# A change to a kernel

A Trainium2 kernel in Tile. Each change is traced through the code before it is run; then its result is given, and at the end why.

## The inputs

From the reference program:

~~~python
D_MODEL = 2048
BATCH = 1
SEQ = 256
DEPTH = 1
N_META = 16
HEAD_DIM = 64
RWKV_HEADS = 16
RWKV_WIDTH = RWKV_HEADS * HEAD_DIM
FOX_HEADS = 16
FOX_WIDTH = FOX_HEADS * HEAD_DIM
DECAY_LORA = 96
AAA_LORA = 96
GATE_LORA = 256
D_FF = -(-8 * D_MODEL // (3 * 256)) * 256
Q_BLOCK = 128
RMS_EPS = 1e-6
GN_EPS = 64e-5
ATTN_SCALE = HEAD_DIM ** -0.5
RWKV_SPLITS = (RWKV_WIDTH, 2 * RWKV_WIDTH, 3 * RWKV_WIDTH,
               3 * RWKV_WIDTH + DECAY_LORA, 3 * RWKV_WIDTH + DECAY_LORA + AAA_LORA)
RWKV_COLS = 3 * RWKV_WIDTH + DECAY_LORA + AAA_LORA + GATE_LORA
FOX_SPLITS = (FOX_WIDTH, 2 * FOX_WIDTH, 3 * FOX_WIDTH)
FOX_COLS = 3 * FOX_WIDTH + FOX_HEADS
N_IN = RWKV_COLS + FOX_COLS + 2 * D_MODEL
F32 = jnp.float32
HYENA_WIDTH = 1024
CONV_WIDTH = 3
FILTER_EMB_DIM = 33
FILTER_HIDDEN = 64
DECAY_TARGET = 1e-2
FAST_DECAY_PCT = 0.3
SLOW_DECAY_PCT = 1.5
DECAY_SHIFT = 0.05
N_HEADS = 8
QK_NOPE_DIM = 128
QK_ROPE_DIM = 64
V_HEAD_DIM = 128
Q_LORA_RANK = 512
def setup_inputs(seed=0):
    out = dict(first_inputs(seed))
    for name, value in second_inputs(seed + 1).items():
        if name != "x":
            out[name + "_2"] = value
    return out
def setup_inputs(seed=0):
    import zlib
    import numpy as np
    out = dict(_drawn_inputs(seed))
    spreads = {}
    factors = {'rwkv_w2': 4.346,
     'rwkv_a0': 2.86,
     'rwkv_k_k': 20.358,
     'rwkv_gn_b': 6.341,
     'fox_q_norm_g': 5.404,
     'fox_k_norm_g': 3.992,
     'hyena_conv_b_2': 3.141,
     'filt_b1_2': 3.743,
     'filt_b2_2': 3.249,
     'ffn_conv_b_2': 5.384,
     'rwkv_gn_w': 2.736,
     'q_norm_gain_2': 2.67}
    for name, (base, spread) in spreads.items():
        noise = np.random.default_rng([zlib.crc32(name.encode()), seed]).standard_normal(out[name].shape)
        drawn = base * np.exp(spread * noise) if base else spread * noise
        out[name] = __import__('jax').numpy.asarray(drawn.astype(out[name].dtype))
    for name, factor in factors.items():
        out[name] = (out[name] * factor).astype(out[name].dtype)
    return out
~~~

## The kernel

This version passes the check below. Parts that the changes do not touch are left out, as marked.

~~~python
import math
from contextlib import ExitStack
import numpy as np
import concourse.bacc as bacc
import concourse.bass as bass
import concourse.tile as tile
from concourse import mybir
from concourse.bass_utils import run_bass_kernel_spmd
F32 = mybir.dt.float32
F32R = mybir.dt.float32r
AF = mybir.ActivationFunctionType
ALU = mybir.AluOpType
AX = mybir.AxisListType
PSUM = bass.MemoryType.PSUM
P = 128
D = 2048
KT = D // P
S = 256
NM = 16
T = S + NM
PAD = 48
L = PAD + T
NC5 = L // 64
HID = 5632
HT = HID // P
C0 = math.exp(-0.5)
BIG = 1e30
PIECE = 8
ROOM = PIECE * (P + 16)
# ... lines 30 to 38 left out
    at, pos = {}, 0
    for n, w in names:
        at[n] = (pos, w)
        pos += w
    return at, pos
COLS, NCOLS = col_layout()
GATES_PER_PAIR = (2, 0, 2, 3, 3, 2, 2, 2, 0)
def in_order():
    out = [("wf", 0), ("ad", 0), ("gd", 0), ("gd", 1)]
    g = 0
    for j in range(9):
        if j < 8:
            out += [("k", j), ("v", j), ("r", j)]
        if j:
            out += [("fk", j - 1), ("fq", j - 1), ("fv", j - 1)]
        for _ in range(GATES_PER_PAIR[j]):
            out.append(("g", g))
            g += 1
    return out + [("g", i) for i in range(g, 32)]
def layout(names):
    at, pos = {}, 0
    for n, w in names:
        at[n] = (pos, w)
        pos += w
    return at, pos
CON, NCON = layout([("ident", 128), ("ones", 128), ("bo", 128), ("i64", 64), ("z30", 30), ("eps", 2)])
CRW, NCRW = layout([("gmask", 128), ("lev", 5 * 64), ("scan", L)])
CFX, NCFX = layout([("caus", 2 * T)])
CML, NCML = layout([("perm", 128), ("cos", S), ("sin", S)])
CHY, NCHY = layout([("dft", 2 * 512), ("idft", 4 * S)])
CFI, NCFI = layout([("zpos", S), ("win", 2 * 1024)])
def shape_constants():
    p = np.arange(P)
    half = p // 64
    def pack(at, n, **vs):
        c = np.zeros((P, n), np.float32)
        for k, v in vs.items():
            s, w = at[k]
            c[:, s : s + w] = np.asarray(v, np.float32).reshape(P, w)
        return c
    z30 = np.zeros((P, 30))
    z30[p, 14 + half] = 1.0
    con = pack(CON, NCON, ident=np.eye(P), ones=np.ones((P, P)),
               bo=half[:, None] == half[None, :], i64=np.concatenate([np.eye(64)] * 2), z30=z30,
               eps=np.tile([[1e-6, 64e-5]], (P, 1)))
# ... lines 84 to 88 left out
    sc = np.ones((P, L))
# ... lines 90 to 98 left out
    cml = pack(CML, NCML, perm=pm, cos=np.concatenate([co] * 4), sin=np.concatenate([-si, si] * 2))
# ... lines 100 to 122 left out
class Builder:
    def __init__(self, nc, tc, a, o, upto, ctx):
        self.nc, self.tc, self.a, self.o, self.upto, self.ctx = nc, tc, a, o, upto, ctx
        self.n = 0
        self.nbank = 0
        self.banks = "dabc"
        self.pending = {}
    def pool(self, ctx, name, bufs=1, space=None, side=None, reuse="tile"):
        kw = {"reuse_waits": reuse}
        if space is not None:
            kw["space"] = space
        if side is not None:
            kw["side"] = side
        return ctx.enter_context(self.tc.tile_pool(name=name, bufs=bufs, **kw))
    def tl(self, pool, shape, tag, dt=F32, bufs=None):
        self.n += 1
        kw = {} if bufs is None else {"bufs": bufs}
        return pool.tile(list(shape), dt, tag=tag, name=f"{tag}_{self.n}", **kw)
    def ps(self, tag, shape=(P, 512)):
        self.n += 1
        return self.psum[tag].tile([P, 512], F32, tag=tag, name=f"ps{tag}_{self.n}")
    def col(self, n, i=0):
        s, w = COLS[n]
        assert i < w
        return self.cols[:, s + i : s + i + 1]
    def con(self, n, rows=P):
        s, w = CON[n]
        return self.cons[:rows, s : s + w]
    def dump(self, name, ap):
        if name in self.o:
            self.nc.sync.dma_start(out=self.o[name], in_=ap)
    def split(self, src, hi, lo):
        self.nc.scalar.copy(hi, src)
        self.nc.vector.tensor_tensor(out=lo, in0=src, in1=hi.bitcast(F32), op=ALU.subtract)
    def weights(self, src, kt, pools=None, size=PIECE, tag="w", off=0, pitch=P):
        nc = self.nc
        praw, phi, plo = pools or (self.wraw, self.whi, self.wlo)
        w = self.tl(praw, [P, size, P], "wr")
        if pools:
            wh, wl = (self.tl(p, [P, size, P], tag + q, F32R) for p, q in ((phi, "h"), (plo, "l")))
        else:
            wh, wl = (self.tl(p, [P, ROOM], tag + q, F32R) for p, q in ((phi, "h"), (plo, "l")))
            at = 0 if pitch > P else off
            wh, wl = (x[:, at : at + size * pitch].rearrange("p (k c) -> p k c", k=size) for x in (wh, wl))
            wh, wl = (x[:, :, off - at : off - at + P] for x in (wh, wl))
        with self.tc.high_priority(offset=2000):
            nc.sync.dma_start(out=w[:, :kt], in_=src)
            self.split(w[:, :kt], wh[:, :kt], wl[:, :kt])
        return wh, wl
    def mm3(self, out, wh, wl, xh, xl, start, stop):
        nc = self.nc
        nc.tensor.matmul(out, lhsT=wh, rhs=xh, start=start, stop=False)
        nc.tensor.matmul(out, lhsT=wl, rhs=xh, start=False, stop=False)
        nc.tensor.matmul(out, lhsT=wh, rhs=xl, start=False, stop=stop)
    def stream(self, name, off=0, away=(), pitch=P):
        w = self.a[name]
        for i in range(w.shape[0]):
            o = off(i) if callable(off) else off
            wh, wl = self.weights(w[i], PIECE, off=(o + 16) % 64 if i in away else o, pitch=pitch)
            for k in range(PIECE):
                yield wh[:, k], wl[:, k]
    def dense(self, out, st, kt, xh, xl, tok):
        for k in range(kt):
            wh, wl = next(st)
            self.mm3(out, wh, wl, xh[:, k, tok], xl[:, k, tok], k == 0, k == kt - 1)
    def group(self, out, st, kt, xh, xl, toks, bring):
        for k in range(kt):
            bring(k)
            for ps, tok in zip(out, toks):
                wh, wl = next(st)
                self.mm3(ps, wh, wl, xh[:, k, tok], xl[:, k, tok], k == 0, k == kt - 1)
    def bank(self):
        self.nbank += 1
        return self.ps(self.banks[self.nbank % len(self.banks)])[:, :S]
    def gained(self, src, gain, hi, lo):
        self.last = self.nc.scalar.activation(out=hi, in_=src, func=AF.Copy, scale=gain)
        self.nc.vector.scalar_tensor_tensor(out=lo, in0=src, scalar=gain, in1=hi.bitcast(F32), op0=ALU.mult, op1=ALU.subtract)
    def sumsq(self, acc, src, first):
        nc = self.nc
        if first:
            nc.scalar.activation(out=acc, in_=src, func=AF.Square)
            return
        if id(acc) in self.pending:
            nc.gpsimd.tensor_tensor(out=acc, in0=acc, in1=self.pending[id(acc)], op=ALU.add)
        sq = self.tl(self.small, [P, S], "ssq", bufs=2)
        nc.scalar.activation(out=sq, in_=src, func=AF.Square)
        self.pending[id(acc)] = sq
    def total(self, acc, n=S):
        ps = self.ps("c")[:, :n]
        last = self.pending.pop(id(acc), None)
        self.nc.tensor.matmul(ps, lhsT=self.con("ones"), rhs=acc, start=True, stop=last is None)
        if last is not None:
            self.nc.tensor.matmul(ps, lhsT=self.con("ones"), rhs=last, start=False, stop=True)
        return ps
    def squares(self, out, src):
        nc = self.nc
        def add(a, b, n):
            nc.vector.tensor_tensor(out=out[:, a : a + n], in0=out[:, a : a + n], in1=out[:, b : b + n], op=ALU.add)
        for k in range(0, KT, 4):
            nc.scalar.activation(out=out[:, k : k + 4], in_=src[:, k : k + 4], func=AF.Square)
            if k:
                add(0, k, 4)
        add(0, 2, 2)
        add(0, 1, 1)
    def headsum(self, ps, w, src, n, pool=None):
        hi, lo = (self.tl(pool or self.small, [P, L if pool is None else n], t)[:, :n] for t in ("rs_r", "rs_q"))
        hi = hi.bitcast(F32R)
        lo = lo.bitcast(F32R)
        self.split(src, hi, lo)
        self.nc.tensor.matmul(ps, lhsT=w, rhs=hi, start=True, stop=False)
        self.nc.tensor.matmul(ps, lhsT=w, rhs=lo, start=False, stop=True)
    def warm_rsqrt(self, src):
        t = self.tl(self.small, [P, 1], "warm")
        self.nc.scalar.activation(out=t, in_=src, func=AF.Abs_reciprocal_sqrt)
    def rstd(self, out, ss, n, scale, eps, floor=None, pool=None, warm=None):
        nc = self.nc
        v = self.tl(pool or self.small, [P, L if pool is None else n], "rs_v")[:, :n]
        r = self.tl(pool or self.small, [P, L if pool is None else n], "rs_r")[:, :n]
        q = self.tl(pool or self.small, [P, L if pool is None else n], "rs_q")[:, :n]
        if floor is None:
            at = (1e-6, 64e-5).index(eps)
            nc.scalar.activation(out=r, in_=ss, func=AF.Abs_reciprocal_sqrt, scale=scale, bias=self.con("eps")[:, at : at + 1])
            nc.vector.tensor_scalar(out=v, in0=ss, scalar1=scale, scalar2=eps, op0=ALU.mult, op1=ALU.add)
        else:
            nc.vector.tensor_scalar(out=v, in0=ss, scalar1=floor, scalar2=None, op0=ALU.max)
            nc.scalar.activation(out=r, in_=v, func=AF.Abs_reciprocal_sqrt)
        nc.scalar.activation(out=q, in_=r, func=AF.Square)
        for x in (r, q) if warm is not None else ():
            nc.tensor.matmul(warm, lhsT=self.con("ones"), rhs=x, start=True, stop=True)
        nc.vector.scalar_tensor_tensor(out=q, in0=q, scalar=-0.5, in1=v, op0=ALU.mult, op1=ALU.mult)
        nc.vector.scalar_tensor_tensor(out=out, in0=q, scalar=1.5, in1=r, op0=ALU.add, op1=ALU.mult)
    def run(self):
# ... lines 255 to 260 left out
        self.wraw = self.pool(ctx, "wraw", 3)
        self.whi = self.pool(ctx, "whi", 3)
# ... lines 263 to 265 left out
        self.acc = self.tl(g, [P, S], "acc")
        real = slice(NM, T)
        al = slice(0, S)
        spill = nc.dram_tensor("spill_h", (P, KT, S), F32, kind="Internal").ap()
        spill2 = nc.dram_tensor("spill_h2", (P, KT, S), F32, kind="Internal").ap()
# ... lines 271 to 344 left out
    def residual(self, i, ps, gain, xh, xl):
        h = self.h[:, i]
        self.nc.vector.tensor_tensor(out=h, in0=ps, in1=h, op=ALU.add)
        self.sumsq(self.acc, h, i == 0)
        self.gained(h, self.col(gain, i), xh[:, i], xl[:, i])
# ... lines 350 to 376 left out
        nc, w, w2 = self.nc, self.pfx, self.pfx2
        ident = self.con("ident")
        kn = self.headnorm(self.proj("fk", j, 0), 0, w, w2, "fk", self.col("kg"))
        qn = self.headnorm(self.proj("fq", j, NM), NM, w, w2, "fq", self.qgs)
        ps = self.proj("fv", j, 0)
# ... lines 382 to 384 left out
        ps = self.ps("b").rearrange("p (c x) -> p c x", c=4)
# ... lines 386 to 422 left out
    def headnorm(self, ps, t0, w, w2, tag, gain):
# ... lines 424 to 429 left out
        ps = self.ps("b")[:, :n]
# ... lines 431 to 434 left out
        return zn
    def softmax(self, sc, mx, sign, w2):
        nc = self.nc
        sm = self.tl(w2, [P, 1], "smx_s")
        nc.scalar.activation(out=sc, in_=sc, func=AF.Exp, scale=sign, bias=mx, accum_out=sm)
        nc.vector.reciprocal(out=sm, in_=sm)
        nc.vector.tensor_scalar(out=sc, in0=sc, scalar1=sm, scalar2=None, op0=ALU.mult)
    def phase_merge(self, pa, mh, ml, filters):
        nc, a = self.nc, self.a
        al = slice(0, S)
        w = self.pool(pa, "pmgy")
        w2 = self.pool(pa, "pmg", 2)
        ys = []
        for n, sp in (("ya", self.sp_ya), ("yb", self.sp_yb)):
            yh, yl = (self.tl(w, [P, 8, S], n + q, F32R) for q in "hl")
            ys.append((sp, yh, yl))
        for j, k in ((0, 2), (2, 2), (4, 2), (6, 2)):
            for sp, yh, yl in ys:
                y = self.tl(w, [P, 2, S], "yraw", bufs=2)
                with self.tc.high_priority(offset=1500):
                    nc.gpsimd.dma_start(out=y, in_=sp[j : j + k].rearrange("j p s -> p j s"))
                    self.split(y, yh[:, j : j + k], yl[:, j : j + k])
        st = self.stream("w_ab", 48)
        self.banks = "dac"
        for i in range(KT):
# ... lines 460 to 465 left out
            for q in range(2):
                ps = self.bank()
                self.dense(ps, st, 8, *ys[q][1:], al)
                nc.vector.scalar_tensor_tensor(out=g[:, q], in0=g[:, q], scalar=1.0, in1=ps, op0=ALU.add, op1=ALU.mult)
            m = self.tl(w2, [P, S], "merged")
# ... lines 471 to 477 left out
    def phase_glu(self, xh, xl, hh, hl):
        nc, a = self.nc, self.a
        al = slice(0, S)
        R = self.R[:, :S]
        with ExitStack() as c:
            w2 = self.pool(c, "pglu", 2)
            st = self.stream("w_gu", 48, (2, 6))
            for i in range(HT):
                ps = self.bank()
                self.dense(ps, st, KT, xh, xl, al)
                g = self.tl(w2, [P, S], "glu_g")
                nc.vector.tensor_tensor(out=g, in0=ps, in1=R, op=ALU.mult)
                nc.scalar.activation(out=g, in_=g, func=AF.Silu)
                ps = self.bank()
                self.dense(ps, st, KT, xh, xl, al)
                u = self.tl(w2, [P, S], "glu_u")
                nc.vector.tensor_tensor(out=u, in0=ps, in1=R, op=ALU.mult)
                nc.vector.tensor_tensor(out=u, in0=u, in1=g, op=ALU.mult)
                self.split(u, hh[:, i], hl[:, i])
    def conv3(self, ps, taps, bias, R, w2, tag):
        nc = self.nc
        p = self.tl(w2, [P, S + 2], "conv_p")
        nc.gpsimd.memset(p[:, 0:1], 0.0)
        nc.gpsimd.memset(p[:, S + 1 : S + 2], 0.0)
        nc.vector.tensor_tensor(out=p[:, 1 : S + 1], in0=ps, in1=R, op=ALU.mult)
        c = self.tl(w2, [P, S], tag, bufs=4 if tag == "hx0" else None)
        nc.vector.tensor_scalar(out=c, in0=p[:, 1 : S + 1], scalar1=taps[1], scalar2=bias, op0=ALU.mult, op1=ALU.add)
        nc.vector.scalar_tensor_tensor(out=c, in0=p[:, 0:S], scalar=taps[0], in1=c, op0=ALU.mult, op1=ALU.add)
        nc.vector.scalar_tensor_tensor(out=c, in0=p[:, 2 : S + 2], scalar=taps[2], in1=c, op0=ALU.mult, op1=ALU.add)
        return c
    def phase_mix(self, xh, xl, ys, rs):
        nc, a = self.nc, self.a
        al = slice(0, S)
        R = self.R[:, :S]
        with ExitStack() as c:
# ... lines 513 to 515 left out
            self.transforms(w, ((self.dh, self.dl, 0), (self.ih, self.il, 1024)))
            cml = self.tl(w, [P, NCML], "cml")
            nc.scalar.dma_start(out=cml, in_=a["cml"])
            cm = lambda n: cml[:, CML[n][0] : CML[n][0] + CML[n][1]]
            win2 = self.stream("w_in2", 48)
            def inproj():
                ps = self.ps("d")[:, :S]
                self.dense(ps, win2, KT, xh, xl, al)
                return ps
            def rope(out, src):
                ps = self.ps("c")[:, :S]
                nc.tensor.matmul(ps, lhsT=cm("perm"), rhs=src, start=True, stop=True)
                t = self.tl(w, [P, S], "rope_t")
                nc.vector.tensor_tensor(out=t, in0=ps, in1=cm("sin"), op=ALU.mult)
                nc.vector.tensor_tensor(out=out, in0=src, in1=cm("cos"), op=ALU.mult)
                nc.vector.tensor_tensor(out=out, in0=out, in1=t, op=ALU.add)
            accq, rq, acck = (self.tl(w, [P, S], n) for n in ("rope_t", "rq", "acch"))
            cqh, cql = (self.tl(w, [P, 4, S], n, F32R) for n in ("hyh", "hyl"))
            for i in range(4):
                t = self.tl(w2, [P, S], "yy")
                nc.vector.tensor_tensor(out=t, in0=inproj(), in1=R, op=ALU.mult)
                self.sumsq(accq, t, i == 0)
                self.gained(t, self.col("qng", i), cqh[:, i], cql[:, i])
            self.rstd(rq, self.total(accq), S, 1.0 / 512, 1e-6)
            nc.vector.tensor_scalar(out=rq, in0=rq, scalar1=192 ** -0.5, scalar2=None, op0=ALU.mult)
            ckv = self.tl(w2, [P, 2, S], "hu")
            for i in range(2):
                nc.vector.tensor_tensor(out=ckv[:, i], in0=inproj(), in1=R, op=ALU.mult)
                self.sumsq(acck, ckv[:, i], i == 0)
            self.rstd(acck, self.total(acck), S, 1.0 / 256, 1e-6)
            kvh, kvl = (self.tl(w, [P, 2, S], n, F32R) for n in ("huh", "hul"))
            for i in range(2):
                nc.vector.scalar_tensor_tensor(out=ckv[:, i], in0=ckv[:, i], scalar=self.col("kvg", i), in1=acck, op0=ALU.mult, op1=ALU.mult)
            self.split(ckv, kvh, kvl)
            kp = self.tl(w, [P, S], "mqp")
            kr = self.tl(w, [P, S], "kr")
            nc.vector.tensor_tensor(out=kp, in0=inproj(), in1=R, op=ALU.mult)
            rope(kr, kp)
            qn, kn, qr = (self.tl(w, [P, n, S], t) for n, t in ((8, "mqn"), (8, "mkn"), (4, "mqr")))
            vt = self.tl(w, [P, 2, 1024], "mvt")
            wq = self.stream("w_q2")
            for i in range(12):
                j, q = divmod(i, 3)
                ps = self.ps("b" if i % 2 else "a")[:, :S]
                self.dense(ps, wq, 4, cqh, cql, al)
                qp = self.tl(w, [P, S], "mqp") if q == 2 else qn[:, 2 * j + q]
                nc.vector.tensor_tensor(out=qp, in0=ps, in1=rq, op=ALU.mult)
                if q == 2:
                    rope(qr[:, j], qp)
            wk = self.stream("w_k2")
            for i in range(8):
                ps = self.ps("b" if i % 2 else "a")[:, :S]
                self.dense(ps, wk, 2, kvh, kvl, al)
                nc.scalar.copy(kn[:, i], ps)
            for q in range(2):
                wh, wl = self.weights(a["w_v2"][q], PIECE)
                wh, wl = (x.rearrange("p (k x) c -> p k (x c)", k=2) for x in (wh, wl))
                for b in range(2):
                    ps = self.ps("b" if b else "a")
                    bs = slice(128 * b, 128 * b + 128)
                    for k in range(2):
                        nc.tensor.matmul(ps, lhsT=kvh[:, k, bs], rhs=wh[:, k], start=k == 0, stop=False)
                        nc.tensor.matmul(ps, lhsT=kvl[:, k, bs], rhs=wh[:, k], start=False, stop=False)
                        nc.tensor.matmul(ps, lhsT=kvh[:, k, bs], rhs=wl[:, k], start=False, stop=k == 1)
                    nc.scalar.copy(vt[:, b, 512 * q : 512 * q + 512], ps)
            acca = self.tl(w, [P, S], "rq")
            acch = self.tl(w, [P, S], "acch")
            hyena = self.hyena(w, w2, inproj, ys, acch)
            for h in range(8):
                hs = slice(64 * (h % 2), 64 * (h % 2) + 64)
                ps = self.ps("a").rearrange("p (b x) -> p b x", b=2)
                for b in range(2):
                    bs = slice(128 * b, 128 * b + 128)
                    nc.tensor.matmul(ps[:, b], lhsT=qn[:, h, bs], rhs=kn[:, h], start=True, stop=False)
                    nc.tensor.matmul(ps[:, b], lhsT=qr[hs, h // 2, bs], rhs=kr[hs], start=False, stop=True)
                mx, sm = (self.tl(w2, [P, 2], n) for n in ("mmx", "msm"))
                nc.vector.tensor_reduce(out=mx, in_=ps, axis=AX.X, op=ALU.max, negate=True)
                sc = self.tl(w2, [P, 2, S], "msc")
                for b in range(2):
                    nc.scalar.activation(out=sc[:, b], in_=ps[:, b], func=AF.Exp, bias=mx[:, b : b + 1], accum_out=sm[:, b : b + 1])
                nc.vector.reciprocal(out=sm, in_=sm)
                pT = self.ps("a").rearrange("p (s b x) -> p s b x", s=2, b=2)
                for b in range(2):
                    nc.vector.tensor_scalar(out=sc[:, b], in0=sc[:, b], scalar1=sm[:, b : b + 1], scalar2=None, op0=ALU.mult)
                    for s_ in range(2):
                        nc.tensor.transpose(pT[:, s_, b], sc[:, b, 128 * s_ : 128 * s_ + 128], self.con("ident"))
                pt = self.tl(w, [P, NCML], "cml")[:, : 4 * P].rearrange("p (s b x) -> p s b x", s=2, b=2)
                nc.scalar.copy(pt, pT)
                ps = self.ps("a")[:, :S]
                for s_ in range(2):
                    nc.tensor.matmul(ps, lhsT=vt[:, s_, 128 * h : 128 * h + 128], rhs=pt[:, s_], start=s_ == 0, stop=s_ == 1)
                y = self.tl(w2, [P, S], "yy")
                nc.scalar.copy(y, ps)
                self.sumsq(acca, y, h == 0)
                self.gained(y, self.col("aog", h), ys[2][:, h], ys[3][:, h])
                hyena(h)
            self.rstd(rs[1], self.total(acca), S, 1.0 / 1024, 1e-6)
            self.rstd(rs[0], self.total(acch), S, 1.0 / 1024, 1e-6)
    def transforms(self, w, jobs):
        for hi, lo, at in jobs:
            raw = self.tl(w, [P, 5 * S], "fspec")[:, :1024]
            self.nc.scalar.dma_start(out=raw, in_=self.a["chy"][:, at : at + 1024])
            self.split(raw, hi, lo)
    def filters(self, c):
        nc, a = self.nc, self.a
        self.spec = nc.dram_tensor("spill_spec", (4, P, 5, S), F32, kind="Internal").ap()
        w = self.pool(c, "pfl", side="right")
        w2 = self.pool(c, "pfl2", 2, side="right")
# ... lines 624 to 627 left out
        nc.scalar.dma_start(out=cfi, in_=a["cfi"])
        fw = self.tl(w, [64, 64 + 64 + 2048], "fw")
        nc.scalar.dma_start(out=fw, in_=a["filt"])
        win = cfi[:, S:].rearrange("p (b c) -> p b c", b=2)
        def sine(ps, bias, freq, tag):
            x, k = (self.tl(w, [64, S], tag + n) for n in "xk")
            nc.vector.tensor_scalar(out=x, in0=ps, scalar1=bias[:64], scalar2=freq[:64], op0=ALU.add, op1=ALU.mult)
            nc.vector.tensor_scalar(out=k, in0=x, scalar1=1.0 / (2.0 * math.pi), scalar2=12582912.0, op0=ALU.mult, op1=ALU.add)
            nc.vector.tensor_scalar(out=k, in0=k, scalar1=12582912.0, scalar2=None, op0=ALU.subtract)
            rest = 2.0 * math.pi
            for bits in (8, 19, 40):
                part = float(np.float32(math.floor(rest * 2.0 ** (bits - 3) + 0.5) / 2.0 ** (bits - 3)))
                rest -= part
                nc.vector.scalar_tensor_tensor(out=x, in0=k, scalar=-part, in1=x, op0=ALU.mult, op1=ALU.add)
            nc.vector.tensor_scalar(out=x, in0=x, scalar1=3.1415925, scalar2=-3.1415925, op0=ALU.min, op1=ALU.max)
            nc.scalar.activation(out=x, in_=x, func=AF.Sin)
            return x
        yield
        ps = self.ps("b")[:64, :S]
        nc.tensor.matmul(ps, lhsT=fw[:33, 0:64], rhs=cfi[:33, 0:S], start=True, stop=True)
        h1 = sine(ps, self.col("f_b1"), self.col("f_f1"), "s1")
        ps = self.ps("b")[:64, :S]
        nc.tensor.matmul(ps, lhsT=fw[:, 64:128], rhs=h1, start=True, stop=True)
        yield
        h2 = sine(ps, self.col("f_b2"), self.col("f_f2"), "s2")
        yield
        for quarter in range(4):
            cs = slice(256 * quarter, 256 * quarter + 256)
            parts = [[self.tl(w, [P, 2, S], f"fl{n}{q}", F32R) for q in "hl"] for n in "sd"]
            for b in range(2):
                fb = []
                for q in range(2):
                    ps = self.ps("b")[:, :S]
                    at = 128 + 1024 * q + 256 * quarter
                    nc.tensor.matmul(ps, lhsT=h2[:, 128 * b : 128 * b + 128], rhs=fw[:, at : at + 256], start=True, stop=True)
                    t = self.tl(w2, [P, S], f"fwin{q}")
                    nc.vector.tensor_tensor(out=t, in0=ps, in1=win[:, b, cs], op=ALU.mult)
                    if b == 0 and q == 1:
                        nc.gpsimd.memset(t[0:1], 0.0)
                    fb.append(t)
                for n, op in enumerate((ALU.add, ALU.subtract)):
                    t = self.tl(w2, [P, S], "fsum")
                    nc.vector.tensor_tensor(out=t, in0=fb[0], in1=fb[1], op=op)
                    self.split(t, parts[n][0][:, b], parts[n][1][:, b])
            yield
            sp = self.tl(w, [P, 5 * S], "fspec").rearrange("p (o c) -> p o c", o=5)
            for n, q, o in ((0, 0, 0), (0, 1, 1), (1, 2, 2), (1, 3, 3), (0, 2, 4)):
                ps = self.ps("b")[:, :S]
                for b in range(2):
                    fs = slice(128 * q, 128 * q + 128)
                    self.mm3(ps, dh[:, b, fs], dl[:, b, fs], parts[n][0][:, b], parts[n][1][:, b], b == 0, b == 1)
                if o < 4:
                    nc.scalar.copy(sp[:, o], ps)
                else:
                    nc.vector.tensor_copy(sp[:, 4], sp[:, 0])
                    nc.vector.tensor_copy(sp[0:1, 4], ps[0:1])
                if o == 1:
                    yield
            nc.gpsimd.memset(sp[0:1, 2], 0.0)
            nc.scalar.dma_start(out=self.spec[quarter], in_=sp)
            yield
        self.banks = "dabc"
    def hyena(self, w, w2, inproj, ys, acc):
        nc = self.nc
        R = self.R[:, :S]
# ... lines 693 to 695 left out
        def conv(kind, j, tag):
            i = 8 * kind + j
            taps = [self.col("cw", 24 * t + i) for t in range(3)]
            return self.conv3(inproj(), taps, self.col("cb", i), R, w2, tag)
        def step(j):
            q = j % 2
            if q == 0:
                st["u"] = self.tl(w2, [P, 2, S], "hu")
                st["uh"], st["ul"] = (self.tl(w, [P, 2, S], n, F32R) for n in ("huh", "hul"))
            u = st["u"][:, q]
            c1 = conv(1, j, "hc")
# ... lines 707 to 709 left out
            for b in range(2):
                nc.tensor.transpose(ps[:, b], u[:, 128 * b : 128 * b + 128], self.con("ident"))
            cs = slice(128 * q, 128 * q + 128)
            self.split(ps, st["uh"][:, :, cs], st["ul"][:, :, cs])
            st[q] = conv(0, j, "hx0")
            if q == 0:
                return
            sp = self.tl(w, [P, 5 * S], "fspec").rearrange("p (o c) -> p o c", o=5)
            nc.scalar.dma_start(out=sp, in_=self.spec[j // 2])
            yh, yl = (self.tl(w, [P, 4, S], n, F32R) for n in ("hyh", "hyl"))
            for f in range(2):
                us = []
# ... lines 722 to 752 left out
        al = slice(0, S)
# ... lines 754 to 770 left out
        def bring(i):
            h = self.h[:, i]
            with self.tc.issue_after(added[i - 2].ins) if i > 1 else ExitStack():
                nc.vector.scalar_tensor_tensor(out=mix[:, i], in0=mix[:, i], scalar=self.col("post", i), in1=rm, op0=ALU.mult, op1=ALU.mult)
            added.append(nc.vector.tensor_tensor(out=h, in0=h, in1=mix[:, i], op=ALU.add))
            self.gained(h, self.col("ffn", i), xh[:, i], xl[:, i])
        return bring, mix
    def phase_conv_glu(self, xh, xl, hh, hl, bring, mix, spill, pf):
        nc, a = self.nc, self.a
        al = slice(0, S)
        R = self.R[:, :S]
        with ExitStack() as c:
# ... lines 783 to 794 left out
            def block():
                if first:
                    return first.pop(0)
                ps = self.bank()
                self.dense(ps, st, KT, xh, xl, al)
                return ps
            for i in range(HT):
# ... lines 802 to 808 left out
                self.split(u, hh[:, i], hl[:, i])
    def phase_last(self, pg, hh, hl, spill):
        nc, a = self.nc, self.a
        w = self.pool(pg, "pl")
# ... lines 813 to 820 left out
        def turn(q):
            b, c = q % 2, q // 2
            ps = self.ps("bc"[b])
            for i in range(4):
                nc.tensor.transpose(ps[:, P * i : P * i + P], h[:, 4 * c + i, P * b : P * b + P], self.con("ident"))
            nc.scalar.copy(hT[:, b, 512 * c : 512 * c + 512], ps)
# ... lines 827 to 864 left out
            def bring(k):
                if k % 2 == 0:
                    with self.tc.high_priority(offset=2000):
                        nc.sync.dma_start(out=xt[:, k : k + 2], in_=a["xT"][:, k : k + 2])
                self.gained(xt[:, k], self.col("n1", k), self.xh[:, k], self.xl[:, k])
                sq = self.tl(p1, [P, T], "sq", bufs=2) if k else acc
                nc.gpsimd.tensor_tensor(out=sq, in0=xt[:, k], in1=xt[:, k], op=ALU.mult)
                if k:
                    nc.gpsimd.tensor_tensor(out=acc, in0=acc, in1=sq, op=ALU.add)
# ... lines 874 to 892 left out
    def proj(self, kind, j, t0):
        assert next(self.order) == (kind, j)
        ps = self.ps("d")[:, : T - t0]
        self.dense(ps, self.win, KT, self.xh, self.xl, slice(t0, T))
        return ps
    def lerp(self, ps, mu, t0, t1, out):
        nc = self.nc
        p = self.tl(self.prw2, [P, T + 2], "p")
        d = self.tl(self.prw, [P, T], "lerp_d")
        if t0 == 0:
            nc.gpsimd.memset(p[:, 0:1], 0.0)
        nc.vector.tensor_tensor(out=p[:, 1 + t0 : 1 + T], in0=ps, in1=self.R[:, t0:T], op=ALU.mult)
        n = T - t1
        nc.vector.tensor_tensor(out=d[:, :n], in0=p[:, t1:T], in1=p[:, t1 + 1 : T + 1], op=ALU.subtract)
        nc.vector.scalar_tensor_tensor(out=out, in0=d[:, :n], scalar=mu, in1=p[:, t1 + 1 : T + 1],
                                       op0=ALU.mult, op1=ALU.add)
    def phase_heads(self):
        nc, a = self.nc, self.a
        dr = lambda n, k: nc.dram_tensor(n, (k, P, S), F32, kind="Internal").ap()
# ... lines 912 to 969 left out
    def gate(self):
        nc, i = self.nc, self.ngate
        self.ngate += 1
        ps = self.proj("g", i, NM)
        t = self.acc
        nc.vector.tensor_tensor(out=t, in0=ps, in1=self.R[:, NM:], op=ALU.mult)
        nc.scalar.activation(out=t, in_=t, func=AF.Tanh, scale=0.5)
        nc.scalar.dma_start(out=self.sp_g[i], in_=t)
    def rwkv_pair(self, j, w):
        nc, a, per = self.nc, self.a, self.per[j % 2]
        w2 = self.prw2
# ... lines 981 to 1000 left out
        ps = self.ps("b")[:, :L]
        self.headsum(ps, self.bo, sq, L)
        kk = self.tl(w, [P, L], "kk")
        self.rstd(kk, ps, L, 1.0, 0.0, floor=1e-24)
# ... lines 1005 to 1018 left out
        ps = self.ps("b")[:, :S]
# ... lines 1020 to 1040 left out
        bs = self.tl(w, [P, NC5, P], "bs")
# ... lines 1042 to 1046 left out
        ps = self.ps("a").rearrange("p (c x) -> p c x", c=4)
# ... lines 1048 to 1057 left out
        def level(i, c0=0):
            m = self.tl(w, [P, NC5, 64], "lm")
            nc.gpsimd.tensor_tensor(out=m[:, c0:], in0=lt[:, c0:], in1=lev[:, i].unsqueeze(1).broadcast_to([P, NC5 - c0, 64]), op=ALU.mult)
            return m
# ... lines 1062 to 1093 left out
        ps = self.ps("a")[:, :P].rearrange("p (c t) -> p c t", c=4)
# ... lines 1095 to 1101 left out
        ps = self.ps("a")[:, :P].rearrange("p (c t) -> p c t", c=4)
# ... lines 1103 to 1141 left out
        ps = self.ps("c")[:, :S]
# ... lines 1143 to 1146 left out
        ps = self.ps("c")[:, :S]
# ... lines 1148 to 1152 left out
        nc.vector.tensor_tensor(out=yc, in0=yc, in1=bv, op=ALU.add)
        lh, ll = self.weights(a["lora"][j][:, 2:4], 2, (self.psm,) * 3, 2, "g")
        ps = self.ps("c")[:, :S]
        for i in range(2):
            self.mm3(ps, lh[:, i], ll[:, i], self.gdh[:, i], self.gdl[:, i], i == 0, i == 1)
        nc.vector.tensor_tensor(out=yc, in0=yc, in1=ps, op=ALU.mult)
        nc.scalar.dma_start(out=self.sp_ya[j], in_=yc)
def tiles_of(w):
    k, m = w.shape
    return np.ascontiguousarray(w.reshape(k // P, P, m // P, P).transpose(2, 1, 0, 3))
def stream_of(blocks):
    return np.ascontiguousarray(blocks.reshape(-1, PIECE, P, P).transpose(0, 2, 1, 3))
def blocks_of(w):
    k, m = w.shape
    return w.reshape(k // P, P, m // P, P).transpose(2, 0, 1, 3)
def padcols(w, before, after):
    return np.pad(w, ((0, 0), (before, after)))
def host(i):
    f = lambda n: np.asarray(i[n])
    out = dict(shape_constants())
    side = lambda b, n: np.concatenate([stream_of(b[:n].swapaxes(0, 1)), stream_of(b[n:])], 0)
    x = np.concatenate([f("meta_tokens"), f("x")[0]], 0)
    out["xT"] = np.ascontiguousarray(x.T.reshape(KT, P, T).transpose(1, 0, 2))
    w = f("w_in")[0]
    r, k, v = w[:, :1024], w[:, 1024:2048], w[:, 2048:3072]
# ... lines 1178 to 1180 left out
    blk = lambda m, j: m[:, P * j : P * j + P]
    parts = {"wf": np.concatenate([padcols(fl, 0, 16), wd], 1), "ad": padcols(ad, 0, 32), "gd": gd, "k": k, "v": v,
             "r": r, "fk": fk, "fq": fq, "fv": fv}
    for j in range(16):
        parts["ga", j], parts["gb", j] = blk(ga, j), blk(gb, j)
    order = [blk(parts[n], j) if n != "g" else parts["gb" if j % 2 else "ga", j // 2] for n, j in in_order()]
    w = blocks_of(np.concatenate(order, 1))
    out["w_in"] = side(w, 4)
    w2 = np.pad(f("rwkv_w2")[0], ((32, 0), (0, 0)))
    a2 = np.pad(f("rwkv_a2")[0], ((0, 32), (0, 0)))
    out["lora"] = tiles_of(np.concatenate([w2, a2, f("rwkv_g2")[0]], 0))
    plain = lambda m: stream_of(blocks_of(m))
    pairs = lambda m: blocks_of(m).reshape(2, HT, KT, P, P).swapaxes(0, 1).reshape(-1, KT, P, P)
    out["w_ab"] = plain(np.concatenate([f("w_branch_a")[0], f("w_branch_b")[0]], 0))
    out["w_o"] = plain(f("w_o")[0])
    out["w_gu"] = stream_of(pairs(f("w_gate_up")[0]))
    out["w_down"] = plain(f("w_down")[0])
    w = f("w_in_2")[0]
    x0, x1, vv = w[:, :1024], w[:, 1024:2048], w[:, 2048:3072]
    kpe = w[:, 3840:]
    order = [w[:, 3072:3840], kpe, kpe]
    for j in range(8):
        order += [blk(x1, j), blk(vv, j), blk(x0, j)]
    out["w_in2"] = plain(np.concatenate(order, 1))
    uq = f("w_uq_2")[0].reshape(512, 8, 192)
    order = []
    for j in range(4):
        order += [uq[:, 2 * j, :128], uq[:, 2 * j + 1, :128], uq[:, 2 * j, 128:], uq[:, 2 * j + 1, 128:]]
    out["w_q2"] = plain(np.concatenate(order, 1))
    ukv = f("w_ukv_2")[0].reshape(256, 8, 256)
    out["w_k2"] = plain(ukv[:, :, :128].reshape(256, 1024))
    out["w_v2"] = np.ascontiguousarray(ukv[:, :, 128:].reshape(2, P, 2, 512).transpose(2, 1, 0, 3)).reshape(2, P, 8, P)
    out["w_out2"] = plain(f("w_out_2")[0])
    out["w_up2"] = side(pairs(f("w_up_2")[0]), 6)
    w = f("w_down_2")[0].reshape(HT // 2, 2, P, 4, 512).transpose(3, 0, 2, 1, 4)
    out["w_down2"] = np.ascontiguousarray(w).reshape(-1, P, PIECE, P)
    out["rows"] = np.ascontiguousarray(f("post_ffn_gain_2"))
    w1 = np.pad(f("filt_w1_2")[0], ((0, 31), (0, 0)))
    out["filt"] = np.ascontiguousarray(np.concatenate([w1, f("filt_w2_2")[0], f("filt_w3_2")[0]], 1))
    cols = np.zeros((P, NCOLS), np.float32)
    def put(n, v, at=0):
        s, wd_ = COLS[n]
        v = np.asarray(v, np.float32)
        v = v.reshape(-1, P).T
        cols[:, s + at : s + at + v.shape[1]] = v
    mu = f("rwkv_mu")[0]
    put("n1", f("norm1_g")[0]); put("n2", f("norm2_g")[0]); put("pre", f("pre_mix_gain_2")[0])
# ... lines 1228 to 1232 left out
    put("qg", np.tile(f("fox_q_norm_g")[0], 2)); put("kg", np.tile(f("fox_k_norm_g")[0], 2))
# ... lines 1234 to 1239 left out
    put("hog", f("hyena_out_gain_2")[0]); put("aog", f("attn_out_gain_2")[0])
    fw = f("ffn_conv_w_2")[0]
    for t in range(3):
        put("fcw", fw[t], HT * t)
    put("fcb", f("ffn_conv_b_2")[0])
    for n, m in (("f_b1", "filt_b1_2"), ("f_f1", "filt_freq1_2"), ("f_b2", "filt_b2_2"), ("f_f2", "filt_freq2_2")):
        put(n, np.pad(f(m)[0], (0, 64)))
    out["cols"] = cols
    return out
NAMES = ["xT", "con", "crw", "cfx", "cml", "chy", "cfi", "cols", "w_in", "lora", "w_ab", "w_o", "w_gu", "w_down",
         "w_in2", "w_q2", "w_k2", "w_v2", "filt", "w_out2", "w_up2", "w_down2", "rows"]
def kernel(**inputs):
    arrays = host(inputs)
    nc = bacc.Bacc("TRN2", target_bir_lowering=False, num_devices=1)
    a = {n: nc.dram_tensor(f"{n}_dram", arrays[n].shape, F32, kind="ExternalInput").ap() for n in NAMES}
    o = {"out": nc.dram_tensor("out_0_dram", (2, P, D), F32, kind="ExternalOutput").ap()}
    with tile.TileContext(nc, schedule_with_timeline_sim=True) as tc:
        with ExitStack() as ctx:
            Builder(nc, tc, a, o, None, ctx).run()
    if not nc.is_finalized():
        nc.finalize()
    r = run_bass_kernel_spmd(nc, [{f"{n}_dram": arrays[n] for n in NAMES}], core_ids=[0])
    y = np.asarray(r.results[0]["out_0_dram"])
    return y.reshape(1, S, D)
~~~

## The check

Each version is built for the chip and then run in the instruction-level simulator with its race detector on. The run must end, and the outputs must be finite and agree with the reference within bounds. A version can fail by a data race, a semaphore race, a deadlock, NaN or inf, wrong values, a read of memory that it has not written, or a refusal by the build. The simulator fills memory that was never written with NaN and refuses most reads of bytes that still belong to an earlier tile. Tile gives a tile its slot at its first write; tiles of one tag take their slots in the order in which the code first writes them, while other ready work may be reordered; a deadlock over slots is found when the kernel is built. The race detector takes semaphore waits and drains, with what follows from them, as order. Queue order serves between TensorE's matmuls and transposes, except in the row-tile case below; on another engine it does not order a compute instruction's write after an earlier compute instruction's read, whatever the distance. It also counts as data races, when nothing orders them, two engines on one PSUM bank and 32-partition quadrant, reads included; two matmuls from different row tiles of one tiling mode into one bank and quadrant; and two Pool instructions in which different Q7 cores both read or both write the same 16 partitions, the cores being counted from each operand's start partition. A wait on an engine's compute instruction covers its earlier compute instructions. Most reads of SBUF or PSUM bytes last written under another tensor's name are refused, padding included.

## Change 1, to the kernel above

~~~diff
--- before.py
+++ after.py
@@ -500,7 +500,7 @@
         nc.gpsimd.memset(p[:, 0:1], 0.0)
         nc.gpsimd.memset(p[:, S + 1 : S + 2], 0.0)
         nc.vector.tensor_tensor(out=p[:, 1 : S + 1], in0=ps, in1=R, op=ALU.mult)
-        c = self.tl(w2, [P, S], tag, bufs=4 if tag == "hx0" else None)
+        c = self.tl(w2, [P, S], tag, bufs=3 if tag == "hx0" else None)
         nc.vector.tensor_scalar(out=c, in0=p[:, 1 : S + 1], scalar1=taps[1], scalar2=bias, op0=ALU.mult, op1=ALU.add)
         nc.vector.scalar_tensor_tensor(out=c, in0=p[:, 0:S], scalar=taps[0], in1=c, op0=ALU.mult, op1=ALU.add)
         nc.vector.scalar_tensor_tensor(out=c, in0=p[:, 2 : S + 2], scalar=taps[2], in1=c, op0=ALU.mult, op1=ALU.add)
@@ -530,7 +530,7 @@
                 nc.vector.tensor_tensor(out=out, in0=src, in1=cm("cos"), op=ALU.mult)
                 nc.vector.tensor_tensor(out=out, in0=out, in1=t, op=ALU.add)
             accq, rq, acck = (self.tl(w, [P, S], n) for n in ("rope_t", "rq", "acch"))
-            cqh, cql = (self.tl(w, [P, 4, S], n, F32R) for n in ("hyh", "hyl"))
+            cqh, cql = (self.tl(w, [P, 4, S], n, F32R) for n in ("cqh", "cql"))
             for i in range(4):
                 t = self.tl(w2, [P, S], "yy")
                 nc.vector.tensor_tensor(out=t, in0=inproj(), in1=R, op=ALU.mult)
@@ -543,30 +543,42 @@
                 nc.vector.tensor_tensor(out=ckv[:, i], in0=inproj(), in1=R, op=ALU.mult)
                 self.sumsq(acck, ckv[:, i], i == 0)
             self.rstd(acck, self.total(acck), S, 1.0 / 256, 1e-6)
-            kvh, kvl = (self.tl(w, [P, 2, S], n, F32R) for n in ("huh", "hul"))
+            kvh, kvl = (self.tl(w, [P, 2, S], n, F32R) for n in ("kvh", "kvl"))
             for i in range(2):
                 nc.vector.scalar_tensor_tensor(out=ckv[:, i], in0=ckv[:, i], scalar=self.col("kvg", i), in1=acck, op0=ALU.mult, op1=ALU.mult)
             self.split(ckv, kvh, kvl)
             kp = self.tl(w, [P, S], "mqp")
-            kr = self.tl(w, [P, S], "kr")
+            kr = self.tl(w2, [P, S], "yy")
             nc.vector.tensor_tensor(out=kp, in0=inproj(), in1=R, op=ALU.mult)
             rope(kr, kp)
-            qn, kn, qr = (self.tl(w, [P, n, S], t) for n, t in ((8, "mqn"), (8, "mkn"), (4, "mqr")))
+            krh, krl = (self.tl(w, [P, S], n, F32R) for n in ("krh", "krl"))
+            self.split(kr, krh, krl)
             vt = self.tl(w, [P, 2, 1024], "mvt")
-            wq = self.stream("w_q2")
-            for i in range(12):
-                j, q = divmod(i, 3)
-                ps = self.ps("b" if i % 2 else "a")[:, :S]
-                self.dense(ps, wq, 4, cqh, cql, al)
-                qp = self.tl(w, [P, S], "mqp") if q == 2 else qn[:, 2 * j + q]
-                nc.vector.tensor_tensor(out=qp, in0=ps, in1=rq, op=ALU.mult)
-                if q == 2:
-                    rope(qr[:, j], qp)
-            wk = self.stream("w_k2")
-            for i in range(8):
-                ps = self.ps("b" if i % 2 else "a")[:, :S]
-                self.dense(ps, wk, 2, kvh, kvl, al)
-                nc.scalar.copy(kn[:, i], ps)
+            def pair(j):
+                qk = [[self.tl(w, [P, 2, S], n + q, F32R) for q in "hl"] for n in ("mq", "mk")]
+                rr = [self.tl(w, [P, S], "mr" + q, F32R) for q in "hl"]
+                wh, wl = self.weights(a["w_qk"][2 * j], PIECE)
+                for i in range(3):
+                    if i == 2:
+                        wh, wl = self.weights(a["w_qk"][2 * j + 1], PIECE)
+                    ps = self.ps("b" if i % 2 else "a")[:, :S]
+                    for k in range(4):
+                        self.mm3(ps, wh[:, 4 * (i % 2) + k], wl[:, 4 * (i % 2) + k], cqh[:, k], cql[:, k], k == 0, k == 3)
+                    qp = self.tl(w, [P, S], "mqp")
+                    nc.vector.tensor_tensor(out=qp, in0=ps, in1=rq, op=ALU.mult)
+                    if i < 2:
+                        self.split(qp, *(x[:, i] for x in qk[0]))
+                    else:
+                        out = self.tl(w2, [P, S], "yy")
+                        rope(out, qp)
+                        self.split(out, *rr)
+                for i in range(2):
+                    ps = self.ps("a" if i % 2 else "b")[:, :S]
+                    for k in range(2):
+                        self.mm3(ps, wh[:, 4 + 2 * i + k], wl[:, 4 + 2 * i + k], kvh[:, k], kvl[:, k], k == 0, k == 1)
+                    self.split(ps, *(x[:, i] for x in qk[1]))
+                return qk, rr
+            heads = pair(0)
             for q in range(2):
                 wh, wl = self.weights(a["w_v2"][q], PIECE)
                 wh, wl = (x.rearrange("p (k x) c -> p k (x c)", k=2) for x in (wh, wl))
@@ -578,7 +590,7 @@
                         nc.tensor.matmul(ps, lhsT=kvl[:, k, bs], rhs=wh[:, k], start=False, stop=False)
                         nc.tensor.matmul(ps, lhsT=kvh[:, k, bs], rhs=wl[:, k], start=False, stop=k == 1)
                     nc.scalar.copy(vt[:, b, 512 * q : 512 * q + 512], ps)
-            acca = self.tl(w, [P, S], "rq")
+            acca = self.acc
             acch = self.tl(w, [P, S], "acch")
             hyena = self.hyena(w, w2, inproj, ys, acch)
             for h in range(8):
@@ -586,11 +598,12 @@
                 ps = self.ps("a").rearrange("p (b x) -> p b x", b=2)
                 for b in range(2):
                     bs = slice(128 * b, 128 * b + 128)
-                    nc.tensor.matmul(ps[:, b], lhsT=qn[:, h, bs], rhs=kn[:, h], start=True, stop=False)
-                    nc.tensor.matmul(ps[:, b], lhsT=qr[hs, h // 2, bs], rhs=kr[hs], start=False, stop=True)
+                    (qs, ks), rr = heads
+                    self.mm3(ps[:, b], *(x[:, h % 2, bs] for x in qs), *(x[:, h % 2] for x in ks), True, False)
+                    self.mm3(ps[:, b], *(x[hs, bs] for x in rr), krh[hs], krl[hs], False, True)
                 mx, sm = (self.tl(w2, [P, 2], n) for n in ("mmx", "msm"))
                 nc.vector.tensor_reduce(out=mx, in_=ps, axis=AX.X, op=ALU.max, negate=True)
-                sc = self.tl(w2, [P, 2, S], "msc")
+                sc = self.tl(w, [P, 2, S], "msc")
                 for b in range(2):
                     nc.scalar.activation(out=sc[:, b], in_=ps[:, b], func=AF.Exp, bias=mx[:, b : b + 1], accum_out=sm[:, b : b + 1])
                 nc.vector.reciprocal(out=sm, in_=sm)
@@ -608,6 +621,8 @@
                 nc.scalar.copy(y, ps)
                 self.sumsq(acca, y, h == 0)
                 self.gained(y, self.col("aog", h), ys[2][:, h], ys[3][:, h])
+                if h in (1, 3, 5):
+                    heads = pair(h // 2 + 1)
                 hyena(h)
             self.rstd(rs[1], self.total(acca), S, 1.0 / 1024, 1e-6)
             self.rstd(rs[0], self.total(acch), S, 1.0 / 1024, 1e-6)
@@ -650,6 +665,12 @@
         nc.tensor.matmul(ps, lhsT=fw[:, 64:128], rhs=h1, start=True, stop=True)
         yield
         h2 = sine(ps, self.col("f_b2"), self.col("f_f2"), "s2")
+        h2h, h2l = (self.tl(w, [64, S], n, F32R) for n in ("h2h", "h2l"))
+        self.split(h2, h2h, h2l)
+        foh, fol = (self.tl(w, [64, 2048], n, F32R) for n in ("foh", "fol"))
+        for q in range(2):
+            fs = slice(1024 * q, 1024 * q + 1024)
+            self.split(fw[:, 128 + 1024 * q : 1152 + 1024 * q], foh[:, fs], fol[:, fs])
         yield
         for quarter in range(4):
             cs = slice(256 * quarter, 256 * quarter + 256)
@@ -658,8 +679,9 @@
                 fb = []
                 for q in range(2):
                     ps = self.ps("b")[:, :S]
-                    at = 128 + 1024 * q + 256 * quarter
-                    nc.tensor.matmul(ps, lhsT=h2[:, 128 * b : 128 * b + 128], rhs=fw[:, at : at + 256], start=True, stop=True)
+                    at = 1024 * q + 256 * quarter
+                    bs = slice(128 * b, 128 * b + 128)
+                    self.mm3(ps, h2h[:, bs], h2l[:, bs], foh[:, at : at + 256], fol[:, at : at + 256], True, True)
                     t = self.tl(w2, [P, S], f"fwin{q}")
                     nc.vector.tensor_tensor(out=t, in0=ps, in1=win[:, b, cs], op=ALU.mult)
                     if b == 0 and q == 1:
@@ -1203,12 +1225,13 @@
         order += [blk(x1, j), blk(vv, j), blk(x0, j)]
     out["w_in2"] = plain(np.concatenate(order, 1))
     uq = f("w_uq_2")[0].reshape(512, 8, 192)
+    ukv = f("w_ukv_2")[0].reshape(256, 8, 256)
     order = []
     for j in range(4):
-        order += [uq[:, 2 * j, :128], uq[:, 2 * j + 1, :128], uq[:, 2 * j, 128:], uq[:, 2 * j + 1, 128:]]
-    out["w_q2"] = plain(np.concatenate(order, 1))
-    ukv = f("w_ukv_2")[0].reshape(256, 8, 256)
-    out["w_k2"] = plain(ukv[:, :, :128].reshape(256, 1024))
+        q = blocks_of(np.concatenate([uq[:, 2 * j, :128], uq[:, 2 * j + 1, :128], uq[:, 2 * j, 128:], uq[:, 2 * j + 1, 128:]], 1))
+        kn = blocks_of(np.concatenate([ukv[:, 2 * j, :128], ukv[:, 2 * j + 1, :128]], 1))
+        order += [q.reshape(-1, P, P), kn.reshape(-1, P, P)]
+    out["w_qk"] = stream_of(np.concatenate(order, 0))
     out["w_v2"] = np.ascontiguousarray(ukv[:, :, 128:].reshape(2, P, 2, 512).transpose(2, 1, 0, 3)).reshape(2, P, 8, P)
     out["w_out2"] = plain(f("w_out_2")[0])
     out["w_up2"] = side(pairs(f("w_up_2")[0]), 6)
@@ -1247,7 +1270,7 @@
     out["cols"] = cols
     return out
 NAMES = ["xT", "con", "crw", "cfx", "cml", "chy", "cfi", "cols", "w_in", "lora", "w_ab", "w_o", "w_gu", "w_down",
-         "w_in2", "w_q2", "w_k2", "w_v2", "filt", "w_out2", "w_up2", "w_down2", "rows"]
+         "w_in2", "w_qk", "w_v2", "filt", "w_out2", "w_up2", "w_down2", "rows"]
 def kernel(**inputs):
     arrays = host(inputs)
     nc = bacc.Bacc("TRN2", target_bir_lowering=False, num_devices=1)
~~~

### Trace

1. The hunks in order.
   - conv3: tag "hx0" goes from 4 buffers to 3.
   - phase_mix: `cqh, cql` move from tags "hyh"/"hyl" to their own, [P,4,S] F32R.
   - `kvh, kvl` move from "huh"/"hul" to their own tags. `kr` becomes a w2 "yy" tile, split into "krh"/"krl".
   - `qn, kn, qr` and the streams w_q2 and w_k2 are replaced by `pair(j)`, with tags "mqh", "mql", "mkh", "mkl", "mrh", "mrl", "mqp", "yy", PSUM tags a and b, and `rope` (PSUM c, "rope_t", cml).
   - `acca` becomes `self.acc` instead of a tile of "rq".
   - Head loop: scores use mm3; "msc" moves from w2 to w; `pair(h // 2 + 1)` is called at h = 1, 3, 5.
   - filters: h2 and the output weights are split into "h2h", "h2l", "foh", "fol"; a plain matmul becomes mm3.
   - host and NAMES: w_q2 and w_k2 become w_qk.

2. hx0 with 3 slots. `st[q] = conv(0, j, "hx0")` makes two tiles per pair of steps. Pair 0 takes slots 0 and 1; pair 1 takes slot 2 and then a freed one. The consumers of a pair sit in the left-out lines of `step`, after the `if q == 0: return`. If they stand there, the third and fourth tiles are requested after the first pair's readers in code order, so 3 slots suffice. The reading lines themselves are left out.

3. The phase_mix space, in bytes per partition, with w at one buffer and w2 at two. Removed: mqn 8192, mkn 8192, mqr 4096, kr 1024, msc 4096 - 2048 = 2048, hx0 1024; sum 24576. Added: cqh and cql 8192, kvh and kvl 4096, krh and krl 2048, mqh, mql, mkh and mkl 8192, mrh and mrl 2048; sum 24576. The two are equal, so this phase does not grow, given those buffer counts.

4. Host layout of w_qk. Per j, q is 128 + 128 + 64 + 64 = 384 columns, that is 3 blocks of 4 k-tiles, 12 tiles. kn is 2 blocks of 2 k-tiles, 4 tiles. Sixteen tiles make two pieces of 8, so 8 pieces in all. Piece 2j holds i = 0 at 0..3 and i = 1 at 4..7. Piece 2j+1 holds the rope block at 0..3 and kn at 4 + 2i + k, up to 7. `4 * (i % 2) + k` gives 0..3, 4..7, 0..3. The indices agree.

5. Lifetimes of the renamed tiles. `cqh`, `kvh` and `rq` are now read by `pair(1)` to `pair(3)` inside the head loop. Step code allocates "hyh" and "huh" there, so separate tags are needed, and they were given. `rq` keeps its slot because `acca = self.acc`. Is `self.acc` free? The first write is `sumsq(acca, y, h == 0)`, a Square over the whole tile; Tile orders it after earlier readers. `self.pending` is keyed by id and popped by `total`. The printed lines show no other user between h = 0 and the final `total`.

6. What else does `pair` read inside the loop? `rope(out, qp)` executes `nc.tensor.matmul(ps, lhsT=cm("perm"), rhs=src, ...)`, and then vector ops reading `cm("sin")` and `cm("cos")`. `cm` slices `cml = self.tl(w, [P, NCML], "cml")`, loaded once by `nc.scalar.dma_start(out=cml, in_=a["cml"])`. So `cml` must now live until `pair(3)` at h = 5. Before the change its last reader was the last rope of the w_q2 loop, ahead of the head loop.

7. Does anything else take the tag "cml"? The unchanged head loop has `pt = self.tl(w, [P, NCML], "cml")[:, : 4 * P]...`, once per head, first written by `nc.scalar.copy(pt, pT)`. That reuse is of the same slot: tag "cml", pool w. The line making w lies in the left-out 513 to 515; `pool` defaults to one buffer, and w2 is the pool's double-buffered companion elsewhere ("pfl" and "pfl2", "pmgy" and "pmg" with 2). One buffer is taken, with that caveat.

8. Running the loop. Before it, rope reads cml for kr, and then in pair(0) for `out`. h = 0: scores, softmax, transposes into pT, then `nc.scalar.copy(pt, pT)` needs the "cml" slot. It is freed only once every accessor of the old tile has finished, and those include the perm matmul and the cos and sin multiplies of pair(1), pair(2), pair(3).

9. Could pair(1)'s rope run ahead of h = 0's copy, so that the slot comes free? The rope of pair(1) needs `qp` at i = 2, made from `ps = self.ps("a")`. PSUM tag "a" tiles are first written in code order: at h = 0 scores, pT, then the output `ps` whose first write is the matmul with `rhs=pt[:, s_]`; then the same three at h = 1; then pair(1)'s i = 0 and i = 2. So pair(1)'s "a" tile cannot be first written before h = 0's output matmul, which reads pt.
   The cycle: pt(h=0) waits for cml's release; the release waits for pair(1)'s rope; that rope waits for its "a" bank; that bank waits its turn behind the output matmul of h = 0; that matmul waits for pt(h=0).

10. A second closing of the same cycle, without PSUM: pair(1) rewrites "mqh", "mkh" and "mrh", one slot each. "mrh" is read by h = 1's score matmuls, so pair(1)'s split waits for them. The rope stands before that split, so this alone does not hold the rope. However "yy" is ordered too: h = 0's `y` is written by `nc.scalar.copy(y, ps)` from the output of pt, and pair(1)'s `out` follows it in tag order. `out` is first written by `rope`'s `in0=src, in1=cm("cos")` multiply, an accessor of cml. So the cycle closes through "yy" as well, whatever number of buffers PSUM "a" has.

11. Would two buffers in w alter it? cml would hold one and pt(h=0) the other; pt(h=1) would then follow pt(h=0), and later heads could turn on the second. The equal totals of step 3 assume one buffer, and msc's move from w2 to w saves space only if w has fewer than w2. One buffer fits.

12. The remaining places. Scores: mm3 with start True and stop False, then K = 64 rows `krh[hs]`, `x[hs, bs]`, both from the same start partition. The start at b = 1 clears the bank's bits only after b = 0's group is done, which the Trainium skill on PSUM allows, since clearing touches bits and not data. filters: h2h, h2l, foh, fol add 1024 + 1024 + 8192 + 8192 = 18432 bytes in pool pfl; the total there cannot be formed from the printed lines. Every 256-column slice of foh is written by the two splits before its read.

13. Weighing. The deadlock over the "cml" slot comes from printed lines on every schedule if w has one buffer: the constants now have readers behind a tile that must take their slot. It would be found when the kernel is built. Lesser possibilities are a space refusal in filters and, if release were not held back, a read of pt's bytes as the rope constants. The forecast is a deadlock.

Verdict before the run: it deadlocks (chance of passing: 4 in 100).

### Result

The version deadlocked.

~~~text
DeadlockException: Deadlock detected!
Tile fspec_3743_23169 (needed by I-23170, InstDMACopy from kernel.py::740) is waiting for a slot of tag 'fspec' of pool 'pmx' (bufs=1); all of that tag's slots are held by fspec_3623_22469.
Tile cml_3529_21898 (needed by I-21899, InstTensorCopy from kernel.py::616) is waiting for a slot of tag 'cml' of pool 'pmx' (bufs=1); all of that tag's slots are held by cml_3409_21224.
Tile mkh_3574_22164 (needed by I-22245, InstTensorCopy from kernel.py::155) is waiting for a slot of tag 'mkh' of pool 'pmx' (bufs=1); all of that tag's slots are held by mkh_3492_21734.
Tile wh_3706_22909 (needed by I-22912, InstTensorCopy from kernel.py::155) is waiting for a slot of tag 'wh' of pool 'whi' (bufs=3); all of that tag's slots are held by wh_3579_22169, wh_3586_22209, wh_3699_22869.
Tile wr_3725_23026 (needed by I-23029, InstDMACopy from kernel.py::169) is waiting for a slot of tag 'wr' of pool 'wraw' (bufs=3); all of that tag's slots are held by wr_3705_22908, wr_3716_22957, wr_3719_22987.
Tile conv_p_3741_23161 (needed by I-23162, InstMemset from kernel.py::500) is waiting for a slot of tag 'conv_p' of pool 'pmx2' (bufs=2); all of that tag's slots are held by conv_p_3722_23017, conv_p_3731_23086.
If the tiles on a line above must be live at the same time, raise bufs= for their tag or give some of them another tag.
  line 1279, in kernel: with tile.TileContext(nc, schedule_with_timeline_sim=True) as tc:
~~~

## Trying a fix

Steps 8 and 9 found this: `cml_3409_21224` is the constants tile, `cml_3529_21898`, 120 names later, the first head's `pt`. It needs another home; `sc` has exactly its 2048 bytes and is dead after the transposes, so nothing grows.

~~~diff
--- before.py
+++ after.py
@@ -613,5 +613,5 @@
                     for s_ in range(2):
                         nc.tensor.transpose(pT[:, s_, b], sc[:, b, 128 * s_ : 128 * s_ + 128], self.con("ident"))
-                pt = self.tl(w, [P, NCML], "cml")[:, : 4 * P].rearrange("p (s b x) -> p s b x", s=2, b=2)
+                pt = sc.rearrange("p s (b x) -> p s b x", b=2)
                 nc.scalar.copy(pt, pT)
                 ps = self.ps("a")[:, :S]
~~~

With `pt` a view of `sc`, nothing requests the "cml" slot after the constants, and the copy only waits for the four transposes that read `sc`. Every other printed one-slot tag turns over in code order, so the remaining waits should be consequences. The phase's space is unchanged. Risks are the left-out readers of "hx0" with three slots, the space of `filters`, and a race or wrong value the deadlock hid. These weigh less than the proven cycle. Chance of passing: 82 in 100.

The patched version passed the check.

The run confirms that with `pt` as a view of `sc` the version builds and passes; the patched version was not run on a chip. The patch cures the fault at no cost in space and keeps the whole change. It adds one order: the next head's `Exp` into the single "msc" slot now waits for both of this head's output matmuls. It already came after the first of them, because the next head's scores are first written in tag "a" after this head's output tile. A tag of its own for `pt` would leave that order out for 2048 bytes, which no run tested.

## Why change 1 failed

The deciding rule stands in the check: a tile gets its slot at its first write, and tiles of one tag are first written in code order. With one slot, the constants' last reader may not depend on the first `pt`. Before the change every `rope` call stood ahead of the head loop, so the constants were dead by then.

On a chip. The build stops while the instructions are being ordered, so no program exists and nothing reaches a chip.

The trace in hindsight. The forecast was right. One remark falls short: step 10 says that the one-slot rewrites alone do not hold the rope, but it weighs only the "mrh" split. `pair(1)`'s split at i = 0 into "mqh" also waits for head 1's score matmuls; until it has read its `qp`, the single "mqp" slot cannot pass on to i = 2, whose `qp` is the rope's source. So the rope is held behind head 1's score matmuls there too. The forecast does not rest on that remark; steps 8 and 9 decided it, and step 10's "yy" path closes the same cycle.

Step 3 recounts to 24576 bytes removed and 24576 added. Steps 3, 7 and 11 assumed one buffer because the pool line is left out; the message gives `pmx` as `bufs=1` and `pmx2` as `bufs=2`. Step 2 rested on left-out lines of `step`.

The doubt about space in `filters`, 18432 bytes, is settled by the patched version, which keeps those lines. The three "hx0" slots are settled likewise. The stale read of step 13 did not occur; the build stopped first.

To carry over. When work that reads a constant tile is moved into a later loop, look for any other tile of the same tag first written in that loop: with one slot, the constant's last reader must not depend on that tile's first write or on anything that follows from it.
